# A change to a kernel

A Trainium2 kernel in raw Bass. Each change is traced through the code before it is run; then its result is given, and at the end why.

## The inputs

From the reference program:

~~~python
D_MODEL = 1024
BATCH = 1
SEQ = 1024
DEPTH = 1
GRID_W = 64
CTX_LEN = 256
N_HEADS = 8
N_KV_HEADS = 2
HEAD_DIM = 64
GROUP = N_HEADS // N_KV_HEADS
ATTN_W = N_HEADS * HEAD_DIM
KV_W = N_KV_HEADS * HEAD_DIM
WINDOW = 128
BLOCK = 128
HYENA_W = D_MODEL // 2
HYENA_ORDER = 2
FILTER_BANDS = 16
FILTER_EMB = 1 + 2 * FILTER_BANDS
FILTER_HIDDEN = 64
DECAY_TARGET = 1e-2
FAST_DECAY_PCT = 0.3
SLOW_DECAY_PCT = 1.5
ROPE_BASE = 10000.0
AXIS_ROT = HEAD_DIM // 2
N_EXPERTS = 16
EC_CAPACITY = 2
D_FF = 2048
N_BRANCHES = 2
EPS = 1e-6
NEG = -1e30
OFF_Q = 3 * HYENA_W
OFF_K = OFF_Q + ATTN_W
OFF_V = OFF_K + KV_W
OFF_G = OFF_V + KV_W
IN_W = OFF_G + N_BRANCHES * D_MODEL
kernel_name = 'hybrid_hyena_swa_ec_dit_layer'
~~~

The reference program's inputs, by name, type and shape:

~~~text
x: float32 [1, 1024, 1024]
c: float32 [1, 1024]
ctx: float32 [1, 256, 1024]
c_ctx: float32 [1024]
ada_w: float32 [1, 1024, 6144]
ada_b: float32 [1, 6144]
norm1: float32 [1, 1024]
norm2: float32 [1, 1024]
w_in: float32 [1, 1024, 4352]
conv_w: float32 [1, 3, 1536]
conv_b: float32 [1, 1536]
filt_w1: float32 [1, 33, 64]
filt_b1: float32 [1, 64]
filt_w2: float32 [1, 64, 64]
filt_b2: float32 [1, 64]
filt_w3: float32 [1, 64, 64]
filt_b3: float32 [1, 64]
filt_freq: float32 [1, 64]
filt_out: float32 [1, 64, 2048]
hyena_bias: float32 [1, 2, 512]
q_norm: float32 [1, 64]
k_norm: float32 [1, 64]
attn_sink: float32 [1, 8]
w_branch_a: float32 [1, 512, 1024]
w_branch_b: float32 [1, 512, 1024]
w_out: float32 [1, 1024, 1024]
router: float32 [1, 1024, 16]
w_gate: float32 [1, 16, 1024, 2048]
w_up: float32 [1, 16, 1024, 2048]
w_down: float32 [1, 16, 2048, 1024]
~~~

## The kernel

This version passes the check below. Parts that the changes do not touch are left out, as marked.

~~~python
from contextlib import ExitStack
import numpy as np
import concourse.bass as bass
from concourse import mybir
P = 128
D = 1024
L = 1024
LC = 256
KD = D // P
NT = L // P
NTC = LC // P
NTA = NT + NTC
# ... lines 13 to 15 left out
HC = HY // 2
# ... lines 17 to 21 left out
HD = 64
# ... lines 23 to 26 left out
CAP = 2 * L // NE
AFF = 32 + NE
# ... lines 29 to 31 left out
FH = 64
EPS = 1e-6
TWO_PI = 2.0 * np.pi
PI_HI = 6.28125
PI_LO = TWO_PI - PI_HI
MAGIC = 1.5 * 2.0 ** 23
# ... lines 38 to 40 left out
NG = NH + NKV
GRP = NH // NKV
ROT = HD // 2
# ... lines 44 to 51 left out
UW = 256
QKV_UNITS = QKV // UW
HY_UNITS = OFF_Q // UW
G_UNITS = 2 * D // UW
UNITS = QKV_UNITS + HY_UNITS + G_UNITS
TABLES = 10
FH2 = FF // D
HU = 4
# ... lines 60 to 67 left out
def unit_column(u):
    if u < QKV_UNITS:
        return OFF_Q + u * UW
    if u < QKV_UNITS + HY_UNITS:
        return (u - QKV_UNITS) * UW
    return OFF_G + (u - QKV_UNITS - HY_UNITS) * UW
# ... lines 74 to 112 left out
def build(nc, A, out):
    root = ExitStack()
    with root:
        taken = []
        def sem(name):
            taken.append(nc.alloc_semaphore(name=name))
            return taken[-1]
# ... lines 120 to 130 left out
        sb, _ = scope(root)
# ... lines 132 to 147 left out
        with ExitStack() as s12:
            sb12, _ = scope(s12)
            g["qkv"] = sb12("qkv", [P, NTA, QKV])
            g["sil"] = sb12("sil", [P, 2, KD])
            with ExitStack() as s:
                sbh, _ = scope(s)
# ... lines 154 to 166 left out
                with ExitStack() as below:
                    sbw, _ = scope(below)
                    g["hf"] = sbw("hf", [P, 3, 512])
                    g["rows1"], g["rows2"] = sbw("rows1", [80, P]), sbw("rows2", [56, P])
                with ExitStack() as below:
                    sbw, _ = scope(below)
# ... lines 173 to 175 left out
                with ExitStack() as below:
                    sbw, _ = scope(below)
# ... lines 178 to 197 left out
        with ExitStack() as s:
            sby, _ = scope(s)
            with ExitStack() as below:
                sbw, _ = scope(below)
                g["wo_hi"], g["wo_lo"] = (sbw(n, [P, KD, D], F32R) for n in ("wo_hi", "wo_lo"))
            with ExitStack() as below:
                sbw, _ = scope(below)
                g["ya_r"], g["yb_r"], g["wa_lo"], g["wb_lo"] = (sbw(n, [P, NCH, D], F32R)
                                                                for n in ("ya_parts", "yb_parts", "w_a_lo", "w_b_lo"))
            with ExitStack() as below:
                sbw, _ = scope(below)
                sbw("pm_first_pad", [P, 96])
                g["pm_first"] = sbw("pm_first", [P, NT, 2, HC])
            with ExitStack() as below:
                sbw, _ = scope(below)
# ... lines 213 to 215 left out
            with ExitStack() as below:
                sbw, _ = scope(below)
# ... lines 218 to 235 left out
        with ExitStack() as s:
            sbe, _ = scope(s)
# ... lines 238 to 240 left out
            with nc.Block() as block:
                @block.sync
                def _(sp):
# ... lines 244 to 253 left out
                def _(pe):
# ... lines 255 to 264 left out
                def _(act):
# ... lines 266 to 275 left out
                def _(pool):
# ... lines 277 to 281 left out
                def _(dve):
# ... lines 283 to 295 left out
def front(g):
    nc, sem, A = g["nc"], g["sem"], g["A"]
# ... lines 298 to 300 left out
    SECTIONS = 2 * D // 512
    NEAR_T = NT // 2
# ... lines 303 to 305 left out
    EARLY = len(groups)
# ... lines 307 to 310 left out
    for i, (u, _, _) in enumerate(groups):
# ... lines 312 to 314 left out
    def bank(i):
        return i % NEAR_T if i < EARLY else (i - EARLY) % BANKS
    def user_before(i):
        return max((j + 1 for j in range(i) if bank(j) == bank(i)), default=0)
    with ExitStack() as s:
# ... lines 320 to 327 left out
        w = sb("w_raw", [P, 2, KD, UW])
        w_parts = sb("w_parts", [P, 2, 2, KD, UW], F32R)
        w_hi, w_lo = ([w_parts[:, u, part] for u in range(2)] for part in range(2))
        with ExitStack() as below:
            sbb, _ = g["scope"](below)
            work = sbb("work", [P, 4 * NG * ROT])
            zs = sbb("zs", [P, 2, L])
            ada2 = sbb("ada_rest", [P, KD, UW])
            acc = sbb("ada_acc", [P, 2, UW])
        x_late = sb("x_in", [P, NTA - NEAR_T, D])
# ... lines 338 to 341 left out
        junk = ub[:, 1:D + 1]
# ... lines 343 to 347 left out
        x_near = spare[:, NTA * QKV - NEAR_T * D:].rearrange("p (t d) -> p t d", d=D)
        x = [x_near[:, t] for t in range(NEAR_T)] + [x_late[:, t] for t in range(NTA - NEAR_T)]
# ... lines 350 to 356 left out
        vec = g["g2row"][0:H2, 768:772]
        quarters = g["g2row"][:, 772:774]
        ada = [g["h_parts"][:, i, :, L // 2:L] for i in range(2)]
        un, kn = ([t[0:H2, 0:512] for t in (a, b, b)]
                  for a, b in ((qkv[:, NT, 0:512], junk[:, 0:512]), (qkv[:, NT + 1, 0:512], junk[:, 512:D])))
        hid = g["hid"]
        p_rows = ps("p_rows", [P, 512])
        p_f = p_sec = p_rows
        p_mod = ps("p_mod", [P, 512])
        pz = ps("p_z", [P, BANKS, 512])
        p_x = pz[:, NEAR_T:NEAR_T + 2]
# ... lines 368 to 370 left out
        fz_ready, f_step, sin_ready = sem("fz_ready"), sem("f_step"), sem("sin_ready")
        ada_in = [sem(f"ada_in{i}") for i in range(2 * SECTIONS)]
# ... lines 373 to 376 left out
        section_done, section_copied, mod_t = sem("section_done"), sem("section_copied"), sem("mod_t")
        mod_ready = sem("mod_ready")
        ss_ready, root_ready, norm_step, xn_ready = sem("ss_ready"), sem("root_ready"), sem("norm_step"), sem("xn_ready")
        x_t, h_f, h_f_act, hi_ready, lo_ready = sem("x_t"), sem("h_f"), sem("h_f_act"), sem("h_hi_ready"), sem("h_lo_ready")
        def tokens(h):
            return (512 * h, 512) if h < 2 else (L, LC)
        w_in = [sem(f"w_in{i}") for i in range(2)]
        w_hi_ready, w_lo_ready = sem("w_hi_ready"), sem("w_lo_ready")
        w_hi_first, w_lo_first = ([sem(f"w_{part}_first{u}") for u in range(2)] for part in ("hi", "lo"))
        wide_zero, wide_ready, quarters_ready = sem("wide_zero"), sem("wide_ready"), sem("quarters_ready")
        group_done, evacuated = sem("group_done"), sem("evacuated")
        ada2_in, acc_step, acc_ready, sums_done = sem("ada2_in"), sem("acc_step"), sem("acc_ready"), sem("sums_done")
# ... lines 389 to 398 left out
        ADA = 4 * D // UW
        GATES = QKV_UNITS + HY_UNITS
        ROWS_AT = UNITS - 2
# ... lines 402 to 407 left out
        def head_rows(kv):
            return slice(HD * kv, HD * kv + HD)
        def key_parts(job, tile, rows, kv):
            token = tile[rows, :, L + P * kv:L + P * kv + P]
            beside = g["k_context"][rows, int(tile is h_lo), kv, :].rearrange("p (c t) -> p c t", t=P)
            if job == NEAR:
                return ((beside, slice(0, 2)), (token[:, 0:2], slice(2, 4)))
            tiles = KEY_TILES[job]
            return ((token[:, tiles[0]:tiles[-1] + 1], slice(0, len(tiles))),)
        def ada_parts(u):
            parts = (u,) if u < GATES else (2 * u - GATES, 2 * u - GATES + 1)
            return [m for m in parts if m < ADA]
        with nc.Block() as block:
            @block.sync
# ... lines 422 to 427 stand in the diff
                    for half in range(2):
                        rows = slice(D // 2 * half, D // 2 * half + D // 2)
                        for part in range(2):
                            at = D * part + UW * i
                            src = A["ada_w"][0][rows, at:at + UW].rearrange("(k p) n -> p k n", p=P)
                            sp.dma_start(ada[i % 2][:, KD // 2 * half:KD // 2 * half + KD // 2, UW * part:UW * part + UW],
                                         src).then_inc(ada_in[2 * i + half], 16)
                def load_x(i):
                    src = A["x"][0, 2 * P * i:2 * P * i + 2 * P, :] if 2 * i < NT else A["ctx"][0]
                    dst = x_near[:, 2 * i:2 * i + 2, :] if 2 * i < NEAR_T else x_late[:, 2 * i - NEAR_T:2 * i - NEAR_T + 2, :]
                    sp.dma_start(dst, src.rearrange("(t p) d -> p t d", p=P)).then_inc(x_in[i], 16)
                def load(u):
                    if 2 <= u < 4:
                        sp.wait_ge(w_lo_first[u - 2], KD // 2)
                    elif u >= 4:
                        sp.wait_ge(w_lo_ready, u - 3)
                    c = unit_column(u)
                    sp.dma_start(w[:, u % 2], A["w_in"][0][:, c:c + UW].rearrange("(k p) n -> p k n", p=P))\
                      .then_inc(w_in[u % 2], 16)
# ... lines 447 to 461 stand in the diff
                for u in range(UNITS):
# ... lines 463 to 469 stand in the diff
                            sp.wait_ge(acc_ready, m)
                        c = 2 * D + UW * m
                        sp.dma_start(ada2[:], A["ada_w"][0][:, c:c + UW].rearrange("(k p) n -> p k n", p=P))\
# ... lines 473 to 490 left out
            def _(pool):
# ... lines 492 to 494 left out
                pool.affine_select(out=ident[:], in_=ident[:], compare_op=ALU.not_equal, fill=1.0, base=0,
# ... lines 496 to 503 left out
                for i, n in enumerate(("filt_b1", "filt_b2", "filt_b3", "filt_freq")):
                    for h in range(2):
                        pool.dma_start(vec[FH * h:FH * h + FH, i:i + 1], A[n].rearrange("o h -> h o")).then_inc(f_in, 16)
# ... lines 507 to 513 left out
                pool.affine_select(out=negI[:], in_=negI[:], compare_op=ALU.not_equal, fill=NEG, base=0,
                                   pattern=[[-1, P]], channel_multiplier=1).then_inc(masks, 1)
                pool.affine_select(out=m_prev[:], in_=m_prev[:], compare_op=ALU.is_ge, fill=1.0, base=0,
                                   pattern=[[1, P]], channel_multiplier=-1).then_inc(masks, 1)
                pool.affine_select(out=m_next[:], in_=m_next[:], compare_op=ALU.is_ge, fill=1.0, base=0,
# ... lines 519 to 521 left out
            def _(act):
# ... lines 523 to 525 left out
                act.dma_start(rows2[36:48, :], A["conv_b"].rearrange("o (j p) -> (o j) p", p=P)).then_inc(rows2_in, 16)
                act.dma_start(rows2[48:56, :], A["hyena_bias"].rearrange("o r (j p) -> (o r j) p", p=P)).then_inc(rows2_in, 16)
# ... lines 528 to 538 stand in the diff
                    u, c, h = groups[i]
                    act.wait_ge(group_done, i + 1)
                    src = pz[:, bank(i), :]
                    if i < FIRST:
                        act.activation(qkv[:, c, 0:2 * UW], src, ACT.Copy).then_inc(evacuated, 1)
                    elif u < QKV_UNITS:
                        act.activation(qkv[:, c, UW * u:UW * u + UW], src[:, 0:UW], ACT.Copy).then_inc(evacuated, 1)
                    elif u < QKV_UNITS + HY_UNITS:
# ... lines 547 to 549 left out
                        else:
                            act.wait_ge(sin_ready, 3)
                        act.activation(ub[:, 1 + 512 * h:513 + 512 * h], src, ACT.Copy).then_inc(evacuated, 1)
                    else:
# ... lines 554 to 558 left out
                        act.activation(gs[:, n % 2, 512 * h:512 * h + 512], src, ACT.Sigmoid).then_inc(evacuated, 1)
# ... lines 560 to 563 left out
                def bank_parts(rows):
                    return p_rows[rows, :].rearrange("p (c t) -> p c t", t=P)
                def turned_high(job):
                    act.wait_ge(turned, job + 1)
                    if job == FIRST_Q:
                        act.wait_ge(qn_ready, NTA)
                        for kv in range(NKV):
                            rows = head_rows(kv)
                            ins = act.activation(g["q_first"][rows, kv].rearrange("p j t -> p (j t)"), p_rows[rows, :],
                                                 ACT.Copy)
                        ins.then_inc(part_hi, 1)
# ... lines 575 to 577 left out
                    for kv in range(NKV):
                        rows = head_rows(kv)
                        for dst, columns in key_parts(job, h_hi, rows, kv):
                            ins = act.activation(dst, bank_parts(rows)[:, columns], ACT.Copy)
                    ins.then_inc(part_hi, 1)
                    act.wait_ge(part_hi, job + 1)
                    for kv in range(NKV):
                        pairs = zip(key_parts(job, h_hi, head_rows(1 - kv), kv), key_parts(job, h_hi, head_rows(kv), kv))
                        for (dst, _), (src, _) in pairs:
                            ins = act.activation(dst, src.bitcast(F32), ACT.Copy)
                    ins.then_inc(k_both, 1)
                def sine(layer):
                    act.wait_ge(f_step, 6 * (layer + 1))
                    act.activation(hid[:], un[layer], ACT.Sin).then_inc(sin_ready, 1)
                def square(t):
                    act.wait_ge(x_in[t // 2], 16)
                    if t:
                        act.wait_ge(ss_ready, t)
                    act.activation(junk, x[t], ACT.Square, accum_out=ss[:, t:t + 1]).then_inc(ss_ready, 1)
# ... lines 597 to 611 left out
                    act.wait_ge(h_f_act if i % 2 else h_f, i // 2 + 1)
                    act.activation(h_hi[:, k, a:a + n], hf[:, i % 3, :n], ACT.Copy).then_inc(hi_ready, 1)
# ... lines 614 to 637 stand in the diff
                        for n in range(FIRST, FIRST + 4):
                            evacuate(n)
# ... lines 640 to 646 left out
                    if i in (KD + 2, KD + 4):
                        square(NT + (i == KD + 4))
                    if i == KD + 5:
                        roots(NT, NTA, 13)
                    if i > 2 * KD and i % 2:
                        evacuate(FIRST + 4 + (i - 2 * KD) // 2)
# ... lines 653 to 660 stand in the diff
                    if u == QKV_UNITS + 1 and i == first[u]:
                        act.wait_ge(q_step, 1)
# ... lines 663 to 668 left out
            def _(dve):
# ... lines 670 to 680 left out
                   .then_inc(quarters_ready, 1)
                def weights_low(u):
# ... lines 683 to 707 stand in the diff
                def modulation(s_):
                    k = slice(2 * s_, 2 * s_ + 2)
                    sums = p_mod[:, 0:4 * KD].rearrange("p (a k v) -> p a k v", a=2, v=2)[:, :, k]
                    parts = mod[:, 0:2 * KD, :].rearrange("p (a k) v -> p a k v", a=2)[:, :, k]
                    bias = cols1[:, 0:2 * KD].rearrange("p (a k) -> p a k", a=2)[:, :, k]
                    dve.wait_ge(mod_t, s_ + 1)
                    dve.tensor_tensor(parts, sums, bias.unsqueeze(3).broadcast_to([P, 2, 2, 2]), ALU.add)\
                       .then_inc(mod_ready, 1)
                    dve.wait_ge(mod_ready, 2 * s_ + 1)
                    dve.scalar_tensor_tensor(out=scale[:, k, :], in0=parts[:, 1], scalar=1.0,
                                             in1=cols1[:, 48 + 2 * s_:50 + 2 * s_].unsqueeze(2).broadcast_to([P, 2, 2]),
                                             op0=ALU.add, op1=ALU.mult).then_inc(mod_ready, 1)
                def norm_tokens(a, b):
                    for t in range(a, b):
                        dve.tensor_scalar(x[t], x[t], r0[:, t:t + 1], None, ALU.mult).then_inc(xn_ready, 1)
# ... lines 723 to 725 left out
                def mean_squares(a, b):
                    dve.wait_ge(ss_ready, b)
                    dve.tensor_scalar(ss[:, a:b], ss[:, a:b], 1.0 / D, EPS, ALU.mult, ALU.add).then_inc(norm_step, 1)
                def token_roots(a, b, steps, roots):
                    inverse_root(dve, root_ready, norm_step, steps, ss[:, a:b], rt[:, a:b], r0[:, a:b], tt[:, a:b], roots)
                mean_squares(0, NEAR_T)
                token_roots(0, NEAR_T, 1, 1)
                norm_tokens(0, NEAR_T)
                def first_low(u, q):
                    dve.wait_ge(w_hi_first[u], q + 1)
                    k = slice(2 * q, 2 * q + 2)
                    dve.tensor_tensor(w_lo[u][:, k], w[:, u, k], w_hi[u][:, k].bitcast(F32), ALU.subtract)\
                       .then_inc(w_lo_first[u], 1)
# ... lines 739 to 753 left out
                for i in range(0, KD, 2):
                    if i != KD - 2:
                        copy_section(i // 2)
# ... lines 757 to 782 stand in the diff
                    if i > KD:
                        low_part(i - 1)
                    if i == 2 * KD:
                        modulate(i)
                    if i == KD + 5:
                        mean_squares(NT, NTA)
# ... lines 789 to 798 stand in the diff
                        dve.wait_ge(sums_done, m - 1)
                    a = acc[:, m % 2]
                    dve.tensor_scalar(a, ada2[:, 0, :], sil[:, 0, 0:1], None, ALU.mult).then_inc(acc_step, 1)
                    for k in range(1, KD):
                        dve.wait_ge(acc_step, (KD - 1) * m + k)
                        dve.scalar_tensor_tensor(out=a, in0=ada2[:, k, :], scalar=sil[:, 0, k:k + 1], in1=a,
                                                 op0=ALU.mult, op1=ALU.add)\
                           .then_inc(acc_step if k < KD - 1 else acc_ready, 1)
                def head_squares(i):
                    a = 0 if i < NT else NH
                    w_ = (NG - a) * HD
                    src = qkv[:, i, HD * a:HD * NG]
                    if i:
                        dve.wait_ge(ssq_ready, i + 1)
                    dve.tensor_tensor(sq[:, 0:w_], src, src, ALU.mult).then_inc(sq_ready, 1)
# ... lines 814 to 817 left out
                def norm_heads(p):
# ... lines 819 to 840 left out
                    s_ = sin[:, i, :].unsqueeze(1).broadcast_to([P, NG, ROT])
                    even, odd = xn[:, :, 0:HD:2], xn[:, :, 1:HD:2]
                    for r, a, b in zip(rope, (even, odd, even, odd), (c, s_, s_, c)):
# ... lines 844 to 854 left out
                def turned_low(job):
                    dve.wait_ge(part_hi, job + 1)
                    for kv in range(NKV):
                        rows = head_rows(kv)
                        if job == FIRST_Q:
                            ins = dve.tensor_tensor(g["q_first"][head_rows(1 - kv), kv].rearrange("p j t -> p (j t)"),
                                                    p_rows[rows, :],
                                                    g["q_first"][rows, kv].rearrange("p j t -> p (j t)").bitcast(F32),
                                                    ALU.subtract)
                            continue
                        for (dst, columns), (high, _) in zip(key_parts(job, h_lo, rows, kv), key_parts(job, h_hi, rows, kv)):
                            ins = dve.tensor_tensor(dst, p_rows[rows, :].rearrange("p (c t) -> p c t", t=P)[:, columns],
                                                    high.bitcast(F32), ALU.subtract)
                    ins.then_inc(part_lo, 1)
                def zero_beside():
                    dve.wait_ge(group_done, first[QKV_UNITS])
                    dve.wait_ge(z_ready, NZ)
                    for kv in range(NKV):
                        rows = head_rows(1 - kv)
                        for dst in (h_lo[rows, :, L + P * kv:L + P * kv + P],
                                    g["k_context"][rows, 1, kv, :].rearrange("p (c t) -> p c t", t=P)):
                            zero = ones[rows, 0:1].unsqueeze(2).broadcast_to(list(dst.shape))
                            ins = dve.tensor_scalar(dst, zero, 0.0, None, ALU.mult)
                    ins.then_inc(k_zero, 1)
# ... lines 879 to 882 left out
                   .then_inc(sinks_ready, 1)
                dve.memset(ssq[:], 1.0).then_inc(ssq_ready, 1)
# ... lines 885 to 892 stand in the diff
                        norm_heads(u - QKV_UNITS - 1)
# ... lines 894 to 900 stand in the diff
                    if u == ROWS_AT:
                        dve.wait_ge(qn_ready, NTA)
# ... lines 903 to 934 left out
                    for m in ada_parts(u):
                        ada_part(m)
            @block.tensor
            def _(pe):
# ... lines 939 to 944 left out
                def turn_early(job):
                    pe.wait_ge(qn_ready, NORMED[job])
                    if job == NEAR:
                        pe.wait_ge(sin_ready, 3)
# ... lines 949 to 957 left out
                def project(i):
                    u, c, h = groups[i]
                    if i >= EARLY and i == first[u]:
                        pe.wait_ge(w_lo_ready, u - 1)
                    if i == EARLY + NEAR_T:
# ... lines 963 to 966 left out
                    for k in range(KD):
                        if h is None:
                            mm = three(pe, pz[:, bank(i), 0:UW], h_hi[:, k, P * c:P * c + P], h_lo[:, k, P * c:P * c + P],
# ... lines 970 to 975 left out
                    if u >= 2 and i == last[u] - 1:
                        for m in (ada_parts(0) if u == 2 else []) + ada_parts(u - 1):
# ... lines 978 to 980 left out
                def first_tokens(k, tiles=range(NEAR_T)):
                    pe.wait_ge(lo_ready, k + 1)
                    if k % 2 == 0:
                        for u in range(2):
                            pe.wait_ge(w_lo_first[u], k // 2 + 1)
                    for t in tiles:
                        mm = three(pe, pz[:, bank(t)].rearrange("p (u n) -> p u n", u=2), h_hi[:, k, P * t:P * t + P],
                                   h_lo[:, k, P * t:P * t + P], w_parts[:, :, 0, k, :], w_parts[:, :, 1, k, :],
                                   k == 0, k == KD - 1)
                        if k == KD - 1:
                            mm.then_inc(group_done, 1)
                def late_tokens(k):
                    pe.wait_ge(lo_ready, KD + k + 1)
                    for i in range(FIRST, FIRST + 4):
# ... lines 995 to 997 left out
                        mm = three(pe, pz[:, bank(i), 0:UW], h_hi[:, k, P * t:P * t + P], h_lo[:, k, P * t:P * t + P],
# ... lines 999 to 1005 left out
                    pe.transpose(p_rows[:, 80:136], rows2[:], ident[0:56, 0:56]).then_inc(rows_t, 1)
# ... lines 1007 to 1020 stand in the diff
                        c = KD * (j // 2) + 2 * s_ + j % 2
                        mm = pe.matmul(p_mod[:, 2 * c:2 * c + 2], mod_rows[:, s_ % 2, P * j:P * j + P], quarters,
# ... lines 1023 to 1025 left out
                fill(6)
                pe.wait_ge(c_in, 32)
                pe.transpose(p_rows[:, 64:80], rows1[64:80], ident[64:80, 64:80]).then_inc(c_turned, 1)
                fill(8)
# ... lines 1030 to 1034 left out
                def turn_tokens(i):
# ... lines 1036 to 1038 left out
                    tiles = range(4 * h, min(4 * h + 4, NTA))
                    pe.wait_ge(xn_ready, tiles[-1] + 1)
# ... lines 1041 to 1077 stand in the diff
                    if k + 2 < KD:
                        turn_tokens(KD + k + 2)
                    late_tokens(k)
                for n in range(4):
                    project(FIRST + 4 + n)
                    turn_tokens(2 * KD + 2 * n)
# ... lines 1084 to 1090 stand in the diff
                        pe.wait_ge(sin_ready, 2)
                        pe.matmul(p_f[:], w3, hid[:], start=True, stop=True).then_inc(fz_ready, 1)
def inverse_root(dve, act_root, step, at, v, root, r, tmp, roots=1):
# ... lines 1094 to 1104 left out
def attention(g):
    nc, sem, A = g["nc"], g["sem"], g["A"]
# ... lines 1107 to 1109 left out
    with ExitStack() as s:
# ... lines 1111 to 1144 left out
        def rows(kv):
            return slice(HD * kv, HD * kv + HD)
# ... lines 1147 to 1189 left out
        def attention_scalar(act):
            def q_high(n, bank):
# ... lines 1192 to 1194 left out
                for kv in range(NKV):
                    ins = act.activation(qS[n][rows(kv), kv].rearrange("p j t -> p (j t)"), bank[rows(kv), :],
                                         ACT.Copy)
                ins.then_inc(qk_hi, 1)
# ... lines 1199 to 1261 left out
        def attention_vector(dve):
            def q_low(n, bank):
                dve.wait_ge(qk_hi, n)
                for kv in range(NKV):
                    ins = dve.tensor_tensor(qS[n][rows(1 - kv), kv].rearrange("p j t -> p (j t)"), bank[rows(kv), :],
                                            qS[n][rows(kv), kv].rearrange("p j t -> p (j t)").bitcast(F32),
                                            ALU.subtract)
                ins.then_inc(qk_lo, 1)
# ... lines 1270 to 1347 left out
        def attention_tensor(pe):
# ... lines 1349 to 1352 left out
            def fill(count):
                for _ in range(count):
                    pe.matmul(p_c[:], ident[:], qkv[:, 0, 0:512], start=True, stop=True)
# ... lines 1356 to 1412 left out
def hyena(g, right, filters):
    with right, ExitStack() as outer:
        sbo, _ = g["scope"](outer)
        sbo("kspec_pad", [P, 96])
        with ExitStack() as below:
            sbb, _ = g["scope"](below)
# ... lines 1419 to 1429 left out
        mm = pe.matmul(out, table[:, h, P * c:P * c + P], x[:, h], start=first and h == 0, stop=last and h == FC - 1)
# ... lines 1431 to 1433 left out
        at = slice(P * c, P * c + P)
        mm = three(pe, out, hi[:, h, at], lo[:, h, at], x_hi[:, h], x_lo[:, h], first and h == 0, last and h == FC - 1)
    return mm
def spectra(g, KS):
    nc, sem, A = g["nc"], g["sem"], g["A"]
# ... lines 1439 to 1441 left out
    with ExitStack() as s:
# ... lines 1443 to 1448 left out
        half = sb("k_half", [P, 2, 2, 2, HC])
# ... lines 1450 to 1494 left out
        def spectra_tensor(pe):
            def filters(i, halves=range(2)):
                o, ch = i // 2, HC * (i % 2)
                for q in halves:
# ... lines 1499 to 1501 left out
                    for h in range(FC):
                        at = 2 * P * q + P * h
                        for half_, j in enumerate(two):
                            rows = slice(FH * half_, FH * half_ + FH)
# ... lines 1506 to 1594 left out
        def spectra_vector(dve):
# ... lines 1596 to 1627 left out
            def even(i, c):
# ... lines 1629 to 1633 left out
                dve.tensor_tensor(half[:, k % 2, 0], cp[:, k % 2], other, ALU.add).then_inc(half_ready, 1)
                dve.tensor_tensor(half[:, k % 2, 1], cp[:, k % 2], other, ALU.subtract).then_inc(freed, 1)
            def both(i, c):
# ... lines 1637 to 1642 left out
                dve.tensor_tensor(k4[:, 0], half[:, k % 2], odd, ALU.add).then_inc(ks_ready, 1)
                dve.tensor_tensor(k4[:, 1], half[:, k % 2], odd, ALU.subtract).then_inc(freed, 1)
# ... lines 1645 to 1679 left out
def convolve(g, KS):
    nc, sem, A = g["nc"], g["sem"], g["A"]
# ... lines 1682 to 1684 left out
    with ExitStack() as s:
# ... lines 1686 to 1713 left out
        def convolve_sync(sp):
# ... lines 1715 to 1724 left out
            def load_merge_input(i, tile, src):
                sp.wait_ge(spec_ready, 2 * FC * (i + 1))
                sp.dma_start(tile, src.rearrange("(c p) n -> p c n", p=P)).then_inc(g["merge_in"], 16)
# ... lines 1728 to 1880 left out
        def gating(dve, i):
            s_ = i % 2
# ... lines 1883 to 1888 left out
        def convolve_vector(dve):
            half = wa[:].rearrange("p o (a z) n -> p o a z n", z=2)
            uv = wb[:].rearrange("p u (g z) n -> p u g z n", z=2)
            steps = 0
            def spectral(k):
# ... lines 1894 to 1896 left out
                for odd in range(2):
                    dve.wait_ge(emptied, first_bank("forward", k) + 2 * odd + 2)
                    one, other = (cp[:, odd, bank].rearrange("p (z n) -> p z n", z=2) for bank in range(2))
                    dve.tensor_tensor(half[:, odd, 0], one, other, ALU.add).then_inc(step, 1)
                    if odd:
                        dve.tensor_tensor(half[:, 1, 1, 1], one[:, 0], other[:, 0], ALU.subtract).then_inc(step, 1)
                        dve.tensor_tensor(half[:, 1, 1, 0], one[:, 1], other[:, 1], ALU.subtract).then_inc(x_read, 1)
                    else:
                        dve.tensor_tensor(half[:, 0, 1], one, other, ALU.subtract).then_inc(x_read, 1)
# ... lines 1906 to 1911 left out
                dve.tensor_tensor(x4[:, 0], half[:, 0], half[:, 1], ALU.add).then_inc(step, 1)
                dve.tensor_tensor(x4[:, 1], half[:, 0], half[:, 1], ALU.subtract).then_inc(step, 1)
# ... lines 1914 to 1947 left out
def merge(g):
    nc, sem, A = g["nc"], g["sem"], g["A"]
# ... lines 1950 to 1956 left out
    with ExitStack() as s:
# ... lines 1958 to 2027 left out
        def half(n):
# ... lines 2029 to 2093 left out
        def merge_tensor(pe):
# ... lines 2095 to 2126 left out
            def fill(count):
                for _ in range(count):
                    mm = pe.matmul(pj[:, 3, 0, 0:P], ident[:], ident[:], start=True, stop=True)
                return mm
# ... lines 2131 to 2232 left out
        def merge_scalar(act):
            def out_high(k, n):
                act.activation(wo_hi[:, k, half(n)], wo[:, k, half(n)], ACT.Copy).then_inc(wo_high, 1)
# ... lines 2236 to 2240 left out
            for i in range(M):
# ... lines 2242 to 2254 left out
                act.activation(mT_hi[:, j, half(h)], ta[:, i % 2], ACT.Copy).then_inc(mt_hi, 1)
            for k in range(NO):
                out_high(k, 1)
            def square(t, n):
                act.wait_ge(xnew_ready, 2 * t + n + 1)
                if t or n:
                    act.wait_ge(sq_ready, 2 * t + n)
                act.activation(junk[:, half(n)], x_new[:, t % XB, half(n)], ACT.Square,
                               accum_out=parts[:, n, t:t + 1]).then_inc(sq_ready, 1)
# ... lines 2264 to 2333 left out
        def merge_vector(dve):
# ... lines 2335 to 2376 left out
            def new_rows(t, n):
# ... lines 2378 to 2381 left out
                dve.tensor_tensor(step[:, half(n)], pj[:, rows_pair(t), n], g["g1row"][:, half(n)], ALU.mult).then_inc(read, 1)
                dve.wait_ge(read, M + 2 * t + n + 1)
                dve.wait_ge(xr_in[t % XB], 16 * (t // XB + 1))
                dve.tensor_tensor(xt, xt, step[:, half(n)], ALU.add).then_inc(xnew_ready, 1)
            def row_root(t):
# ... lines 2387 to 2390 left out
                dve.tensor_scalar(ss[:, c], ss[:, c], 1.0 / D, EPS, ALU.mult, ALU.add).then_inc(v_step, 1)
# ... lines 2392 to 2490 left out
def load_unit(sp, g, e, i):
    if i < GU:
        c, q = divmod(i, 2 * HU)
        w = g["A"]["w_gate"] if q < HU else g["A"]["w_up"]
        rows, columns = slice(256 * (q % HU), 256 * (q % HU) + 256), slice(D * c, D * c + D)
    else:
        j = i - GU
        w, rows, columns = g["A"]["w_down"], slice(256 * j, 256 * j + 256), slice(0, D)
    src = w[0][bass.ds(e, 1), rows, columns].rearrange("e (k p) n -> p (e k) n", p=P)
    sp.dma_start(g["ring"][:, i % RAW].rearrange("p (k n) -> p k n", k=2), src).then_inc(g["raw_in"][i % RAW], 16)
# ... lines 2501 to 2506 left out
def experts(g):
    nc, sem, A = g["nc"], g["sem"], g["A"]
# ... lines 2509 to 2511 left out
    with ExitStack() as s:
        sb, ps = g["scope"](s)
        r_hi = sb("r_hi", [P, PARTS, 2048], F32R)
        with ExitStack() as below:
            sbb, _ = g["scope"](below)
# ... lines 2517 to 2589 left out
        def experts_scalar(act):
# ... lines 2591 to 2595 left out
            def turn_x(e, q, n, bank):
                act.wait_ge(turn, n + 1)
                for k in range(4):
                    ins = act.activation(xf[:, q, k, :], p_t[:, bank, P * k:P * k + P], ACT.Identity,
                                         bias=mod[:, 24 + 4 * q + k, 0:1], scale=A2[:, 4 * q + k:4 * q + k + 1])
                    if k % 2:
                        ins.then_inc(turn_f, 1)
# ... lines 2603 to 2628 left out
        def experts_vector(dve):
# ... lines 2630 to 2685 left out
            def choose(a, b):
                for r in range(a, b):
# ... lines 2688 to 2692 left out
                    dve.max_index(rows[:, at], vals[:, at], aff).then_inc(found, 1)
# ... lines 2694 to 2713 left out
            def first_half_of_first():
                for i in range(2 * HU - 1, NATIVE):
                    if i == 2 * HU - 1:
                        product_of_halves(0, 0, i)
                        choose(CAP // 8 - 2, CAP // 8)
                        dve.tensor_copy(idx_f[:], rows[:]).then_inc(as_float, 1)
# ... lines 2720 to 2829 left out
            def fill(count, columns):
                for _ in range(count):
                    pe.matmul(p_y[:, 0:columns], ident[:], ring[:, 0, 0:columns], start=True, stop=True)
# ... lines 2833 to 2849 left out
def kernel(**inputs):
# ... lines 2851 to 2855 left out
    A = {n[3:]: nc.dram_tensor(n, a.shape, mybir.dt.from_np(a.dtype), kind="ExternalInput").ap()
# ... lines 2857 to 2861 left out
~~~

## The check

Each version is built for the chip and then run in the instruction-level simulator with its race detector on. The run must end, and the outputs must be finite and agree with the reference within bounds. A version can fail by a data race, a semaphore race, a deadlock, NaN or inf, wrong values, a read of memory that it has not written, or a refusal by the build. The simulator fills memory that was never written with NaN and refuses most reads of bytes that still belong to an earlier tile.

## Change 1, to the kernel above

~~~diff
--- before.py
+++ after.py
@@ -422,6 +422,12 @@
             def _(sp):
                 sp.dma_start(rows1[64:72, :], A["c"].rearrange("o (j p) -> (o j) p", p=P)).then_inc(c_in, 16)
                 sp.dma_start(rows1[72:80, :], A["c_ctx"].rearrange("(j p) -> j p", p=P)).then_inc(c_in, 16)
+                def load_first(half):
+                    rows = slice(D // 2 * half, D // 2 * half + D // 2)
+                    for u in range(2):
+                        c = unit_column(u)
+                        src = A["w_in"][0][rows, c:c + UW].rearrange("(k p) n -> p k n", p=P)
+                        sp.dma_start(w[:, u, KD // 2 * half:KD // 2 * half + KD // 2], src).then_inc(w_in[u], 16)
                 def load_section(i):
                     if i >= 2:
                         sp.wait_ge(section_done, i - 1)
@@ -447,15 +453,16 @@
                 load_x(0)
                 load_x(1)
                 load_section(0)
-                load(0)
-                load(1)
+                load_first(0)
                 load_section(1)
+                load_first(1)
                 load_section(2)
                 load_x(2)
                 load_x(3)
                 load_section(3)
                 load_x(4)
                 load(2)
+                load(3)
                 sp.wait_ge(lo_ready, len(GROUPS))
                 sp.dma_start(nsink[:].rearrange("p k j -> p (k j)"), A["attn_sink"][0, :].partition_broadcast(P))\
                   .then_inc(sink_in, 16)
@@ -463,7 +470,7 @@
                     if u == 2:
                         for t, n in ((cos, "rope_cos"), (sin, "rope_sin")):
                             sp.dma_start(t[:], A[n].rearrange("(t p) d -> p t d", p=P)).then_inc(small_in, 16)
-                    if 3 <= u + 2 < UNITS:
+                    if 4 <= u + 2 < UNITS:
                         load(u + 2)
                     for m in ada_parts(u):
                         if m:
@@ -528,11 +535,11 @@
                 act.wait_ge(c_ready, 1)
                 act.activation(sig[:], cols1[:, 64:80], ACT.Sigmoid).then_inc(sig_ready, 1)
                 def first_high(u, q):
-                    act.wait_ge(w_in[u], 16)
+                    act.wait_ge(w_in[u], 16 * (q // 2 + 1))
                     k = slice(2 * q, 2 * q + 2)
                     act.activation(w_hi[u][:, k], w[:, u, k], ACT.Copy).then_inc(w_hi_first[u], 1)
                 def high_part(u):
-                    act.wait_ge(w_in[u % 2], 16 * (u // 2 + 1))
+                    act.wait_ge(w_in[u % 2], 16 * (u // 2 + 2))
                     act.wait_ge(group_done, last[u - 2])
                     act.activation(w_hi[u % 2][:], w[:, u % 2], ACT.Copy).then_inc(w_hi_ready, 1)
                 def evacuate(i):
@@ -614,24 +621,21 @@
                 for t in range(NEAR_T):
                     square(t)
                 roots(0, NEAR_T, 1)
-                first_high(0, 0)
                 for i in range(0, KD, 2):
                     modulate_act(i + 1)
                     high_tokens(i)
                     high_tokens(i + 1)
                     if i == 0:
-                        first_high(0, 1)
-                        first_high(1, 0)
-                        first_high(1, 1)
+                        for q in range(2):
+                            first_high(0, q)
+                            first_high(1, q)
+                    if i == 2:
                         for q in (2, 3):
                             first_high(0, q)
                             first_high(1, q)
-                    if i == 2:
-                        square(NEAR_T)
-                        square(NEAR_T + 1)
                     if i == 4:
-                        square(NEAR_T + 2)
-                        square(NEAR_T + 3)
+                        for t in range(NEAR_T, NT):
+                            square(t)
                         roots(NEAR_T, NT, 7)
                 for i in range(KD, len(GROUPS)):
                     if i == 2 * KD:
@@ -653,8 +657,8 @@
                 sine(0)
                 act.wait_ge(padded, 2)
                 for i in range(EARLY, len(groups)):
-                    if i in (EARLY + 3, EARLY + 8):
-                        sine(1 + (i == EARLY + 8))
+                    if i in (EARLY + 5, EARLY + 9):
+                        sine(1 + (i == EARLY + 9))
                     u = groups[i][0]
                     if u >= 2 and i == first[u] and u + 1 < UNITS:
                         high_part(u + 1)
@@ -683,25 +687,31 @@
                     dve.wait_ge(w_hi_ready, u - 1)
                     dve.tensor_tensor(w_lo[u % 2][:], w[:, u % 2], w_hi[u % 2][:].bitcast(F32), ALU.subtract)\
                        .then_inc(w_lo_ready, 1)
+                def filter_steps(layer, a, b):
+                    at = 6 * layer
+                    for n in range(a, b):
+                        if n:
+                            dve.wait_ge(f_step, at + n)
+                        if n == 0:
+                            dve.wait_ge(fz_ready, layer + 1)
+                            if layer:
+                                dve.wait_ge(sin_ready, layer)
+                            ins = dve.tensor_scalar(un[layer], p_f[:], vec[:, layer:layer + 1], vec[:, 3:4], ALU.add, ALU.mult)
+                        elif n == 1:
+                            ins = dve.tensor_scalar(kn[layer], un[layer], 1.0 / TWO_PI, MAGIC, ALU.mult, ALU.add)
+                        elif n == 2:
+                            ins = dve.tensor_scalar(kn[layer], kn[layer], -MAGIC, None, ALU.add)
+                        elif n == 3:
+                            ins = dve.scalar_tensor_tensor(out=un[layer], in0=kn[layer], scalar=-PI_HI, in1=un[layer],
+                                                           op0=ALU.mult, op1=ALU.add)
+                        elif n == 4:
+                            ins = dve.scalar_tensor_tensor(out=un[layer], in0=kn[layer], scalar=-PI_LO, in1=un[layer],
+                                                           op0=ALU.mult, op1=ALU.add)
+                        else:
+                            ins = dve.tensor_scalar(un[layer], un[layer], 3.1415925, -3.1415925, ALU.min, ALU.max)
+                        ins.then_inc(f_step, 1)
                 def filter_layer(layer):
-                    at = 6 * layer
-                    dve.wait_ge(fz_ready, layer + 1)
-                    if layer:
-                        dve.wait_ge(sin_ready, layer)
-                    dve.tensor_scalar(un[layer], p_f[:], vec[:, layer:layer + 1], vec[:, 3:4], ALU.add, ALU.mult)\
-                       .then_inc(f_step, 1)
-                    dve.wait_ge(f_step, at + 1)
-                    dve.tensor_scalar(kn[layer], un[layer], 1.0 / TWO_PI, MAGIC, ALU.mult, ALU.add).then_inc(f_step, 1)
-                    dve.wait_ge(f_step, at + 2)
-                    dve.tensor_scalar(kn[layer], kn[layer], -MAGIC, None, ALU.add).then_inc(f_step, 1)
-                    dve.wait_ge(f_step, at + 3)
-                    dve.scalar_tensor_tensor(out=un[layer], in0=kn[layer], scalar=-PI_HI, in1=un[layer], op0=ALU.mult, op1=ALU.add)\
-                       .then_inc(f_step, 1)
-                    dve.wait_ge(f_step, at + 4)
-                    dve.scalar_tensor_tensor(out=un[layer], in0=kn[layer], scalar=-PI_LO, in1=un[layer], op0=ALU.mult, op1=ALU.add)\
-                       .then_inc(f_step, 1)
-                    dve.wait_ge(f_step, at + 5)
-                    dve.tensor_scalar(un[layer], un[layer], 3.1415925, -3.1415925, ALU.min, ALU.max).then_inc(f_step, 1)
+                    filter_steps(layer, 0, 6)
                 def copy_section(s_):
                     dve.wait_ge(section_done, s_ + 1)
                     dve.tensor_copy(mod_rows[:, s_ % 2], p_sec[:]).then_inc(section_copied, 1)
@@ -757,26 +767,17 @@
                     else:
                         mean_squares(NEAR_T, NT)
                         token_roots(NEAR_T, NT, 7, 2)
+                        copy_section(i // 2)
                         norm_tokens(NEAR_T, NEAR_T + 2)
-                        copy_section(i // 2)
-                        norm_tokens(NEAR_T + 2, NEAR_T + 3)
-                    if i == 2:
-                        first_low(0, 2)
                     modulation(i // 2)
                     modulate(i)
-                    if i == 0:
-                        first_low(0, 0)
                     low_part(i)
                     low_part(i + 1)
-                    if i == 0:
-                        first_low(1, 0)
-                        first_low(0, 1)
-                        first_low(1, 1)
-                    if i == 2:
-                        first_low(1, 2)
-                        first_low(0, 3)
-                        first_low(1, 3)
-                norm_tokens(NEAR_T + 3, NT)
+                    if i in (0, 2):
+                        for q in (i, i + 1):
+                            first_low(0, q)
+                            first_low(1, q)
+                norm_tokens(NEAR_T + 2, NT)
                 for i in range(KD, len(GROUPS)):
                     if i % 2 == 0 and i != 2 * KD:
                         modulate(i)
@@ -789,10 +790,14 @@
                     if i == KD + 7:
                         token_roots(NT, NTA, 13, 3)
                         norm_tokens(NT, NTA)
-                    if i == 2 * KD + 3:
+                    if i == 2 * KD + 2:
+                        filter_steps(0, 0, 2)
+                    if i == 2 * KD + 4:
                         weights_low(2)
+                    if i == 2 * KD + 6:
+                        filter_steps(0, 2, 4)
                 low_part(len(GROUPS) - 1)
-                filter_layer(0)
+                filter_steps(0, 4, 6)
                 def ada_part(m):
                     dve.wait_ge(ada2_in, 16 * (m + 1))
                     if m >= 2:
@@ -885,8 +890,6 @@
                 dve.wait_ge(ssq_ready, 1)
                 filter_layer(1)
                 for u in range(1, UNITS):
-                    if u == 2:
-                        filter_layer(2)
                     if 3 <= u + 1 < UNITS:
                         weights_low(u + 1)
                     if GATES <= u <= QKV_UNITS + NTA:
@@ -894,7 +897,11 @@
                     for job in LOW_AT.get(u, ()):
                         turned_low(job)
                     if u and not QKV_UNITS <= u < GATES:
-                        for m in (ada_parts(0) if u == 1 else []) + ada_parts(u):
+                        if u == 1:
+                            for m in ada_parts(0):
+                                ada_part(m)
+                            filter_layer(2)
+                        for m in ada_parts(u):
                             ada_part(m)
                     if u == GATES:
                         zero_beside()
@@ -1007,14 +1014,14 @@
                 def fill(count):
                     for _ in range(count):
                         pe.matmul(pz[:, NEAR_T - 1, 0:P], ident[:], ident[:], start=True, stop=True)
-                def sums(s_):
-                    for k in range(KD):
-                        if k % (KD // 2) == 0:
-                            pe.wait_ge(ada_in[2 * s_ + k // (KD // 2)], 32)
+                def sums(s_, half):
+                    pe.wait_ge(ada_in[2 * s_ + half], 32)
+                    for k in range(KD // 2 * half, KD // 2 * half + KD // 2):
                         quarter = slice(QUARTER * (k % 4), QUARTER * (k % 4) + QUARTER)
                         mm = pe.matmul(p_sec[quarter, :], sil_wide[:, k, :], ada[s_ % 2][:, k, :],
                                        start=k < 4, stop=k >= KD - 4)
-                    mm.then_inc(section_done, 1)
+                    if half:
+                        mm.then_inc(section_done, 1)
                 def fold(s_):
                     pe.wait_ge(section_copied, s_ + 1)
                     for j in range(4):
@@ -1041,37 +1048,44 @@
                     for n, t in enumerate(tiles):
                         mm = pe.transpose(p_x[:, i % 2, P * n:P * n + P], x[t][:, P * k:P * k + P], ident[:])
                     mm.then_inc(x_t, 1)
+                fill(24)
+                sums(0, 0)
+                fill(12)
+                sums(0, 1)
                 turn_tokens(0)
                 turn_tokens(1)
-                sums(0)
                 fold(0)
                 fill(16)
                 turn_tokens(2)
                 first_tokens(0)
                 turn_tokens(3)
-                sums(1)
+                sums(1, 0)
+                sums(1, 1)
                 first_tokens(1, range(0, 2))
                 fold(1)
                 first_tokens(1, range(2, NEAR_T))
+                sums(2, 0)
                 turn_tokens(4)
+                first_tokens(2)
                 turn_tokens(5)
-                sums(2)
-                first_tokens(2)
+                sums(2, 1)
+                first_tokens(3, range(0, 2))
                 fold(2)
-                first_tokens(3)
+                first_tokens(3, range(2, NEAR_T))
                 turn_tokens(6)
                 turn_tokens(7)
-                first_tokens(4, range(0, 2))
-                sums(3)
-                first_tokens(4, range(2, NEAR_T))
+                first_tokens(4)
+                sums(3, 0)
+                sums(3, 1)
+                first_tokens(5, range(0, 2))
                 fold(3)
-                first_tokens(5)
+                first_tokens(5, range(2, NEAR_T))
                 pe.wait_ge(f_in, 16 * 15)
                 pe.wait_ge(section_copied, SECTIONS)
                 pe.matmul(p_f[:], w1[:, 0, :], feat[:, 0:512], start=True, stop=False)
                 pe.matmul(p_f[:], w1[:, 1, :], feat[:, 512:L], start=False, stop=True).then_inc(fz_ready, 1)
+                first_tokens(6)
                 turn_tokens(KD)
-                first_tokens(6)
                 turn_tokens(KD + 1)
                 first_tokens(7)
                 for k in range(KD):
@@ -1084,7 +1098,7 @@
                     turn_tokens(2 * KD + 2 * n + 1)
                 for i in range(EARLY, len(groups)):
                     project(i)
-                    if i == EARLY + 1:
+                    if i == EARLY + 2:
                         pe.wait_ge(sin_ready, 1)
                         pe.matmul(p_f[:], w2, hid[:], start=True, stop=True).then_inc(fz_ready, 1)
                     if i == EARLY + 6:
~~~

### Trace

1. Hunks in order.
- SP: new `load_first(half)`, two DMAs per call, one per `u`, into `w[:, u, 4*half:4*half+4]`, each adding 16 to `w_in[u]`.
- SP order: `load(0)`, `load(1)` become `load_first(0)`, `load_section(1)`, `load_first(1)`; `load(3)` moves up beside `load(2)`; the loop guard becomes `4 <= u + 2`.
- ACT: `first_high` waits `16 * (q // 2 + 1)`; `high_part` waits `16 * (u // 2 + 2)`; first_high calls and squares are regrouped; `sine(1)` and `sine(2)` move to EARLY+5 and EARLY+9.
- DVE: `filter_steps` splits layer 0; the first_low, copy_section, norm and weights_low places move; `filter_layer(2)` moves into u == 1.
- PE: `sums` is split in halves; early order and fills change; the w2 matmul moves to EARLY+2.

2. Addresses of the first loads. KD = 8, so half 0 covers rows 0 to 511 and k = 0..3; half 1 covers rows 512 to 1023 and k = 4..7. Each destination `[P, 4, 256]` matches a source of 512 rows by 256 columns. `unit_column(0)` and `unit_column(1)` are those `load(0)` and `load(1)` used. The whole of w[:, 0] and w[:, 1] is written, so shapes and coverage are right.

3. Values of `w_in[u]`. The two halves bring it to 32. `load(2)` brings w_in[0] to 48, and `load(3)` brings w_in[1] to 48. `high_part(2)` waits 16*(1+2) = 48, `high_part(3)` the same, `high_part(4)` 64. Middle and final trips keep one increment per load. The totals agree.

4. Can a wait at 16 be met before half 0 has landed? The consumer is `act.wait_ge(w_in[u], 16 * (q // 2 + 1))`: 16 for q = 0 and 1, 32 for q = 2 and 3. On SP, `load_first(0)` issues w_in[0] and w_in[1] DMAs; then `load_section(1)` runs. Its only printed wait is under `if i >= 2:`, so it does not stop; then `load_first(1)` issues the second pair, with no wait in itself. Both DMAs for w_in[0] are therefore in flight together, with nothing on SP observing the first before issuing the second.

5. What the queue guarantees. The Trainium skill's DMA page, on why a semaphore rises by 16, says that engines finish independently and that two in-flight DMAs sharing a semaphore can fill each other's count. For w_in[0], twelve engines of half 0 plus four of half 1 give 16, and k = 0, 1 may still be stale on partitions of the four unfinished engines. Same-queue issue does not repair that: the skill says completion is not FIFO per issuing engine. So the q = 0 wait can be met by different increments.

6. Could another edge order half 0 before the ACT wait? `first_high(0, 0)` now follows `high_tokens(0)` and `high_tokens(1)`, which depend on `h_f`, `x_in[0]`, `x_in[1]`, and section 0's `ada_in`. None is incremented by half 0. Those waits make it likely in time, not ordered. The wait at 32 for q = 2 is sound, since it needs all increments, but comes after the q = 0 and 1 reads.

7. Is this pattern elsewhere in the unit loads? `load(2)` waits `w_lo_first[0]` >= 4; the last of those four increments follows `first_high(0, 3)`, which waited 32. So `load(2)` is issued after both halves landed. `load(3)` follows `w_lo_first[1]` the same way. `load(4)` waits `w_lo_ready` 1, after `high_part(2)` saw 48. `ada_in` has two DMAs per semaphore, but its wait is 32, the full count. Only the new wait at 16 is partial.

8. Could a hang come first? ACT at i == 0 does q = 0, 1 for both units, and DVE does `first_low` q = 0, 1 there; i == 2 does q = 2, 3 on both. Each w_lo_first reaches 4. PE `first_tokens(0)` needs lo_ready 1 and w_lo_first 1; `first_tokens(4)` needs 3, produced in the i == 2 trip. No cycle shows up.

9. Sections. `sums(1, 0)` restarts p_sec after `fold(0)` waited `section_copied` 1; `sums(2, 0)` comes after `fold(1)` and its wait for 2; `sums(3, 0)` after `fold(2)`. `section_done` still rises once per section, on half 1. DVE `copy_section(3)` stands before `modulation(3)`, which needs `fold(3)`; order holds. In the last trip, ACT's four squares at i == 4 give ss_ready 8 before DVE's `mean_squares(4, 8)` at i == 6.

10. Filter chain. Layer 0's steps run at 2*KD+2, 2*KD+6 and after the loop, each waiting f_step n in order; the total is still 6. `sine(0)` waits 6 on ACT. PE's w2 matmul waits sin_ready 1 after EARLY+2. `sine(1)` at EARLY+5 waits f_step 12; DVE's `filter_layer(1)` supplies it. PE's w3 matmul at EARLY+6 waits sin_ready 2, given before ACT evacuates EARLY+5. `sine(2)` at EARLY+9 needs f_step 18, from `filter_layer(2)` in u == 1, whose fz_ready 3 comes from EARLY+6. That chain closes.

11. Early overwrite by step 0 of layer 0? un[0] is `qkv[0:H2, NT, 0:512]`, lying over x_near. Its near-tile transposes belong to token group h = 0, finished before i = 2*KD+2. The junk columns belong to un[1] and kn[1], not this layer. The placement of `high_part(2)` is left out; `weights_low(2)` moved later on DVE, so it demands nothing sooner.

12. Weighing. The new partial wait on `w_in[u]` at 16, with two unordered DMAs incrementing it, exists on every schedule as a missing order, and is met at the first `first_high`. A data race on `w` is its consequence, but the semaphore ambiguity is the root and is met first. The forecast is a semaphore race.

Verdict before the run: it fails with a semaphore race (chance of passing: 4 in 100).

### Result

The version failed with a semaphore race.

~~~text
SemaphoreRace: Activation (I-257) waits for semaphore $145 w_in0 >= 16, which can be met by SP (I-60) (incremented it to 16) and also by SP (I-66) (incremented it to 32): on hardware the wait may pass after either.
~~~

## Trying a fix

Step 5 found it: I-60 is `load_first(0)` and I-66 `load_first(1)`, both for u = 0, and I-257 is the wait of `first_high` at 16. `w_in[1]` has the same slip. Each half needs its own semaphore; the existing pair can be indexed by `half`.

~~~diff
--- before.py
+++ after.py
@@ -428,5 +428,5 @@
                         c = unit_column(u)
                         src = A["w_in"][0][rows, c:c + UW].rearrange("(k p) n -> p k n", p=P)
-                        sp.dma_start(w[:, u, KD // 2 * half:KD // 2 * half + KD // 2], src).then_inc(w_in[u], 16)
+                        sp.dma_start(w[:, u, KD // 2 * half:KD // 2 * half + KD // 2], src).then_inc(w_in[half], 16)
                 def load_section(i):
                     if i >= 2:
@@ -536,5 +536,5 @@
                 act.activation(sig[:], cols1[:, 64:80], ACT.Sigmoid).then_inc(sig_ready, 1)
                 def first_high(u, q):
-                    act.wait_ge(w_in[u], 16 * (q // 2 + 1))
+                    act.wait_ge(w_in[q // 2], 32)
                     k = slice(2 * q, 2 * q + 2)
                     act.activation(w_hi[u][:, k], w[:, u, k], ACT.Copy).then_inc(w_hi_first[u], 1)
~~~

Each semaphore takes two increments for its half, and 32 counts both. `load(2)` and `load(3)` are issued only after `w_lo_first` reaches 4, behind the last `first_high` wait on their semaphores, and still bring them to 48 for `high_part`. No semaphore is added. A unit now also waits for the other unit's half, which nothing blocks. What remains is a second fault in the reordered filter, section or token steps, partly in left-out lines. Chance of passing: 83 in 100.

The patched version passed the check.

The pass confirms that one semaphore per half, waited for at its full 32, cures the fault in the simulator; the patched version was not run on a chip. The halves still load and start separately. Given up is a little independence: `first_high(0, 0)` now waits for unit 1's half as well. "What remains is a second fault" named only a risk, and the run met no such fault. The try's doubt about that rested partly on left-out lines.

## Why change 1 failed

The deciding rule comes from the Trainium skill's page on DMA bandwidth and descriptors: a semaphore counts engines that finish independently, so two DMAs in flight can fill each other's count. The page reports stale partitions observed on trn2. A chip could therefore copy stale `w[:, u, k]` into `w_hi`; this is not run here. Before the change each unit had one load, and `w_lo_first` held back the next.

The trace in hindsight. Steps 4 and 5 decided it, and both hold. Step 6 rightly refused to take the later ACT position as an order.

Step 3's totals also hold in the patched version: each `w_in` semaphore reaches 32, now from the two units' DMAs of one half, and 48 after `load(2)` or `load(3)`. That is why `high_part` needed no edit. Step 7's order through `w_lo_first` still keeps those loads behind the `first_high` waits.

The patched version keeps the moved section halves, filter steps and `load(3)`, so its pass bears out the outcome of steps 8 to 11 in the simulator and closes the doubt left in step 11 there. Step 11 rested on the left-out definition of `spare`, and it left the placement of `high_part(2)` open.

To carry over. When one load is split into several DMAs on one semaphore so that a consumer can start on the first part, check what orders the later parts. A wait for the first part alone is safe if each later part's increment is ordered after that wait, or after the increments that it counted. If it is ordered after neither, wait for the full sum, or give the part that is waited for alone a semaphore that the unordered parts do not raise.
